# A change to a kernel

A Trainium2 kernel in Tile. Each change is traced through the code before it is run; then its result is given, and at the end why.

## The inputs

From the reference program:

~~~python
D_MODEL = 1024
BATCH = 1
SEQ = 512
DEPTH = 2
N_GROUPS = 4
GROUP_HEADS = 4
GROUP_WIDTH = D_MODEL // N_GROUPS
HEAD_DIM = GROUP_WIDTH // GROUP_HEADS
MIX_WIDTH = N_GROUPS * GROUP_WIDTH
CONV_WIDTH = 3
RWKV_DECAY_RANK = 64
RWKV_ICLR_RANK = 64
RWKV_GATE_RANK = 128
RWKV_GN_EPS = 64e-5
RET_CHUNK = 128
MLA_Q_RANK = 384
MLA_KV_RANK = 128
MLA_NOPE = 64
MLA_ROPE = 32
MLA_V = 64
ATTN_BLOCK = 128
D_FF = 2816
ROPE_BASE = 10000.0
NORM_EPS = 1e-6
MAX_POS_OFFSET = 4096
IN_SPLITS = (
    GROUP_WIDTH, GROUP_WIDTH, GROUP_WIDTH,
    GROUP_WIDTH, GROUP_WIDTH, GROUP_WIDTH,
    RWKV_DECAY_RANK, RWKV_DECAY_RANK,
    RWKV_ICLR_RANK, RWKV_ICLR_RANK,
    RWKV_GATE_RANK,
    GROUP_WIDTH, GROUP_WIDTH, GROUP_WIDTH, GROUP_WIDTH,
    MLA_Q_RANK, MLA_KV_RANK + MLA_ROPE,
)
IN_WIDTH = sum(IN_SPLITS)
kernel_name = 'hybrid_parallel_mixer_encoder'
~~~

The reference program's inputs, by name, type and shape:

~~~text
x: float32 [1, 512, 1024]
positions: int32 [1, 512]
ffn1_norm: float32 [2, 1024]
ffn1_w_gate: float32 [2, 1024, 2816]
ffn1_w_up: float32 [2, 1024, 2816]
ffn1_w_down: float32 [2, 2816, 1024]
mix_norm: float32 [2, 1024]
w_in: float32 [2, 1024, 3488]
w_out: float32 [2, 1024, 1024]
conv_w: float32 [2, 3, 256]
rwkv_w0_f: float32 [2, 256]
rwkv_w0_b: float32 [2, 256]
rwkv_w2_f: float32 [2, 64, 256]
rwkv_w2_b: float32 [2, 64, 256]
rwkv_a0_f: float32 [2, 256]
rwkv_a0_b: float32 [2, 256]
rwkv_a2_f: float32 [2, 64, 256]
rwkv_a2_b: float32 [2, 64, 256]
rwkv_g2: float32 [2, 128, 256]
rwkv_k_k: float32 [2, 256]
rwkv_k_a: float32 [2, 256]
rwkv_r_k: float32 [2, 4, 64]
rwkv_lnx_g: float32 [2, 256]
rwkv_lnx_b: float32 [2, 256]
ret_gn_g: float32 [2, 256]
mla_q_a_norm: float32 [2, 384]
mla_q_b: float32 [2, 384, 384]
mla_kv_a_norm: float32 [2, 128]
mla_kv_b: float32 [2, 128, 512]
ffn2_norm: float32 [2, 1024]
ffn2_w_gate: float32 [2, 1024, 2816]
ffn2_w_up: float32 [2, 1024, 2816]
ffn2_w_down: float32 [2, 2816, 1024]
final_norm: float32 [1024]
~~~

## The kernel

This version passes the check below. Parts that the changes do not touch are left out, as marked.

~~~python
import math
from contextlib import ExitStack
import numpy as np
import concourse.bass as bass
import concourse.tile as tile
from concourse import mybir
F32 = mybir.dt.float32
F32R = mybir.dt.float32r
I32 = mybir.dt.int32
AF = mybir.ActivationFunctionType
ALU = mybir.AluOpType
AX = mybir.AxisListType
P = 128
D = 1024
KD = D // P
T = 512
NT = T // P
L = 2
FF = 2816
NF = FF // P
HALF = NF // 2
W = 256
AHEAD = 4000
PIECE = 512
MLA_TAGS = (("mm", "mm", "mm"), ("mm", "mm", "mm"), ("b", "a", "mm"), ("b", "a", "mm"))
H = 4
N = 64
C = 64
NC = T // C
QR = 384
EPS = 1e-6
GN_EPS = 64e-5
C0 = math.exp(-0.5)
CX, CB, CC = 0, 256, 512
RR, RK, RV = 768, 1024, 1280
WD, AD, GD = 1536, 1664, 1792
TQ, TK, TV, TG = 1920, 2176, 2432, 2688
QA, CKV, KR = 2944, 3328, 3456
WOUT = [0, 1, 4, 5, 2, 3, 6, 7]
VEC = {}
def _vec_layout():
    if VEC:
        return VEC["_n"]
    n = 0
    for l in range(L):
        for name, cols in (("ffn1_norm", 8), ("mix_norm", 8), ("ffn2_norm", 8), ("conv0", 2), ("conv1", 2),
                           ("conv2", 2), ("w0_f", 2), ("w0_b", 2), ("a0_f", 2), ("a0_b", 2), ("k_k", 2),
                           ("k_a", 2), ("r_k", 2), ("ret_gn", 2), ("qa_norm", 3), ("kv_norm", 1)):
            VEC[(name, l)] = n
            n += cols
    VEC[("final_norm", 0)] = n
    n += 8
    VEC["_n"] = n
    return n
CON = {}
def _consts():
    p = np.arange(P)
    parts = []
    def add(name, a):
        a = np.asarray(a, np.float32).reshape(P, -1)
        CON[name] = (sum(x.shape[1] for x in parts), a.shape[1])
        parts.append(a)
    add("ident", np.eye(P))
    add("hm2", np.stack([p < 64, p >= 64], 1))
# ... lines 65 to 71 left out
    for par in range(2):
        f = [row <= i64, row < i64]
        b = [row >= i64, row > i64]
        add(f"gm{par}", np.concatenate((f + b[::-1]) if par == 0 else (f[::-1] + b), 1))
    add("nm", np.concatenate([row < i64, row > i64], 1))
    t = np.arange(T)
# ... lines 78 to 92 left out
    for tt in range(NT):
        j = (tt % 2) * P + p
        e = (256 - j) if tt < 2 else j
        kd[:, tt, :] = N ** -0.5 * np.exp(e[:, None] * lg[None])
    add("kd", kd)
    c = np.concatenate(parts, 1)
    big = []
    u = np.arange(384)
    for h in range(H):
        big.append(N ** -0.5 * np.exp(lg[h] * np.abs(u[None] - 128 - p[:, None])))
    qd = np.zeros((P, 2, T))
    for j in range(2):
        for e in range(2):
            ex = np.where(t < 256, 256 - t, t - 256)
            qd[64 * e:64 * e + 64, j] = np.exp(ex * lg[2 * j + e])[None]
    big.append(qd.reshape(P, -1))
    return c.astype(np.float32), np.concatenate(big, 1).astype(np.float32)
_consts()
class K:
    NV, NFS = 19, 23
    def __init__(self, ctx, tc, I, out, dbg=None):
        self.ctx, self.tc, self.nc, self.I, self.out = ctx, tc, tc.nc, I, out
        self.dbg = dbg or {}
    def dump(self, name, ap):
        if name in self.dbg:
            self.nc.sync.dma_start(self.dbg[name], ap)
    def setup(self):
        tc, nc, I = self.tc, self.nc, self.I
        e = self.ctx.enter_context
        self.per = e(tc.tile_pool(name="per", bufs=1))
        self.ring = e(tc.tile_pool(name="ring", bufs=2))
        self.tmp = e(tc.tile_pool(name="tmp", bufs=2))
        self.psp = e(tc.tile_pool(name="ps", bufs=2, space=bass.MemoryType.PSUM))
        self.dr = e(tc.tile_pool(name="dr", bufs=2, space=bass.MemoryType.DRAM))
        per = self.per
        self.vec = per.tile([P, _vec_layout()], F32, name="vec")
        nc.sync.dma_start(self.vec, I["vec"])
        warm = self.tmp.tile([P, 1], F32, name="warm", bufs=1)
        nc.vector.memset(warm, 0.0)
        nc.scalar.activation(warm, warm, AF.Copy, scale=1.0)
        self.x = [self.ft(f"x{d}") for d in range(KD)]
        first = self.ring.tile([P, 2048], F32, name="w_raw", tag="w_raw", bufs=2)
        self.first = first
        for d in range(KD):
            nc.sync.dma_start(self.x[d], I["xT"][:, d, :])
            if d in (0, 3):
                q = 512 * (d // 3)
                nc.sync.dma_start(first[:, q:q + 512], I["gu1"][0, 0][:, q:q + 512])
        nc.sync.dma_start(first[:, 1024:2048], I["gu1"][0, 0][:, 1024:2048])
        self.con_t = per.tile([P, I["con"].shape[1]], F32, name="con_t")
        nc.sync.dma_start(self.con_t, I["con"])
        self.rc = per.tile([P, T], F32, name="rc")
        self.rs = per.tile([P, T], F32, name="rs")
        self.mt = per.tile([P, T], F32, name="mt")
    def vt(self, name, shape=(P, 2, T), dt=F32):
        return self.per.tile(list(shape), dt, name=name, tag="v", bufs=self.NV)
    def ft(self, name, shape=(P, T), dt=F32):
        return self.per.tile(list(shape), dt, name=name, tag="f", bufs=self.NFS)
    def ht(self, name, shape=(P, 2, T), dt=F32):
        return self.per.tile(list(shape), dt, name=name, tag="h", bufs=KD)
    def ps(self, name, tag, shape=(P, T)):
        return self.psp.tile(list(shape), F32, name=name, tag=tag, bufs={"mm": 3, "a": 2, "b": 3}[tag])
    def con(self, name):
        a, n = CON[name]
        return self.con_t[:, a:a + n]
    def v(self, name, l, j=0):
        c = VEC[(name, l)] + j
        return self.vec[:, c:c + 1]
    def rope_tables(self):
        nc, V, A = self.nc, self.nc.vector, self.nc.scalar
        M = 1.5 * 2.0 ** 23
        pos_i = self.ft("pos_i", dt=I32)
        nc.sync.dma_start(pos_i, self.I["pos"].partition_broadcast(P)[:, 0, :])
        pos = self.ft("pos")
        V.tensor_copy(pos, pos_i)
# ... lines 168 to 170 left out
        for key, dst in (("rc", self.rc), ("rs", self.rs), ("mt", self.mt)):
            a, _ = CON[key]
            col = lambda i: self.con_t[:, a + i:a + i + 1]
            ang = self.ft("ang")
            V.tensor_scalar(ang, pos, col(0), None, ALU.mult)
            kk = self.ft("kk")
            V.tensor_scalar(kk, ang, 1.0 / (2 * math.pi), col(1), ALU.mult, ALU.add)
            V.tensor_scalar(kk, kk, M, M, ALU.add, ALU.subtract)
            V.scalar_tensor_tensor(ang, kk, -c1, ang, ALU.mult, ALU.add)
            V.scalar_tensor_tensor(ang, kk, -c2, ang, ALU.mult, ALU.add)
            V.tensor_scalar(ang, ang, col(2), lim, ALU.add, ALU.min)
            V.tensor_scalar(ang, ang, -lim, None, ALU.max)
            A.activation(dst, ang, AF.Sin, scale=col(3))
    def rsqrt(self, out, ss, n, scale, eps, who="r", op=ALU.add):
        V = self.nc.vector
        v = self.tmp.tile([P, 16], F32, name="rq_v", tag="rq_v" + who)[:, :n]
        t = self.tmp.tile([P, 16], F32, name="rq_t", tag="rq_t" + who)[:, :n]
        r = self.tmp.tile([P, 16], F32, name="rq_r", tag="rq_r" + who)[:, :n]
        V.tensor_scalar(v, ss, scale, eps, ALU.mult, op)
        V.tensor_scalar(r.bitcast(I32), v.bitcast(I32), 1, None, ALU.logical_shift_right)
        V.tensor_scalar(r.bitcast(I32), r.bitcast(I32), -1.0, float(0x5f3759df), ALU.mult, ALU.add)
        for i in range(3):
            V.tensor_tensor(t, r, r, ALU.mult)
            V.scalar_tensor_tensor(t, t, -0.5, v, ALU.mult, ALU.mult)
            V.scalar_tensor_tensor(out if i == 2 else r, t, 1.5, r, ALU.add, ALU.mult)
    def bcast(self, ps, nat):
        for tt in range(NT):
            m = self.nc.tensor.matmul(ps[:, P * tt:P * tt + P], nat[:, tt:tt + 1].to_broadcast([P, P]),
                                      self.con("ident"), start=True, stop=True)
        return m
    def bcast2(self, ps, src, t):
        nc = self.nc
        nc.vector.tensor_copy(t.rearrange("p (t h n) -> p t h n", t=NT, h=2),
                              src.unsqueeze(3).to_broadcast([P, NT, 2, N]))
        for tt in range(NT):
            nc.tensor.transpose(ps[:, P * tt:P * tt + P], t[:, P * tt:P * tt + P], self.con("ident"))
    def norm_part(self, d, gain, l, square=True):
        nc, V, A = self.nc, self.nc.vector, self.nc.scalar
        x = self.x[d]
        if d == 0:
            self.acc = self.ft("acc")
            self.xh, self.xl, self.xo = [], [], []
        if gain == "final_norm":
            self.norm_square(d, True)
            o = self.ft("o")
            A.activation(o, x, AF.Copy, scale=self.v(gain, 0, d))
            self.xo.append(o)
            return
        hl = self.ht(f"xg{d}", dt=F32R)
        g = self.v(gain, l, d)
        A.activation(hl[:, 0], x, AF.Copy, scale=g)
        V.scalar_tensor_tensor(hl[:, 1], x, g, hl[:, 0].bitcast(F32), ALU.mult, ALU.subtract)
        self.xh.append(hl[:, 0])
        self.xl.append(hl[:, 1])
        if square:
            self.norm_square(d)
    def norm_square(self, d, last=False):
        nc, A, x = self.nc, self.nc.scalar, self.x[d]
        if d == 0:
            A.activation(self.acc, x, AF.Square)
        else:
            self.sq = self.ft("sq")
            A.activation(self.sq, x, AF.Square)
            if d < KD - 1 or not last:
                nc.gpsimd.tensor_tensor(self.acc, self.acc, self.sq, ALU.add)
    def norm_sum(self, last=False):
        nc = self.nc
        acc = self.acc
        ps = self.ps("st", "a")
        for i, a in enumerate((acc, self.sq)[:1 + last]):
            for tt in range(NT):
                c = NT * i + tt
                m = nc.tensor.matmul(ps[:, c:c + 1], a[:, P * tt:P * tt + P], self.con("ones"), start=True, stop=True)
        rn = self.tmp.tile([P, NT], F32, name="rn", tag="rn")
        ss = ps[:, 0:NT]
        if last:
            ss = self.tmp.tile([P, NT], F32, name="ss", tag="m_s2", bufs=1)
            nc.vector.tensor_copy(ss, ps[:, 0:NT])
            nc.vector.tensor_tensor(ss, ps[:, NT:2 * NT], ss, ALU.add)
        self.rsqrt(rn, ss, NT, 1.0 / D, EPS)
        self.rn = rn
        return m
    def norm_spread(self, last=False):
        nc, V = self.nc, self.nc.vector
        pb = self.ps("pb", "a")
        m = self.bcast(pb, self.rn)
        rb = self.tmp.tile([P, T], F32, name="rb", tag="rb", bufs=1)
        (nc.scalar.copy if last else V.tensor_copy)(rb, pb)
        self.rb, self.pb = rb, pb
        return m
    def split(self, raw, n, piece=1024):
        hi = self.ring.tile([P, 1152], F32R, name="w_hi", tag="w_hi", bufs=2)[:, :n]
        lo = self.ring.tile([P, 1152], F32R, name="w_lo", tag="w_lo", bufs=2)[:, :n]
        with self.tc.high_priority(offset=AHEAD):
            for a in range(0, n, piece):
                s = slice(a, min(a + piece, n))
                self.split_hi = self.nc.scalar.copy(hi[:, s], raw[:, s])
                self.nc.vector.tensor_tensor(lo[:, s], raw[:, s], hi[:, s].bitcast(F32), ALU.subtract)
        return hi, lo
    def load(self, src, n):
        raw = self.ring.tile([P, 2048], F32, name="w_raw", tag="w_raw", bufs=2)[:, :n]
        self.nc.sync.dma_start(raw, src)
        return raw
    def mm3(self, ps, hi, lo, xh, xl, start, stop):
        T_ = self.nc.tensor
        T_.matmul(ps, hi, xh, start=start, stop=False)
        T_.matmul(ps, hi, xl, start=False, stop=False)
        T_.matmul(ps, lo, xh, start=False, stop=stop)
    def ffn(self, l, which, then, between=None):
        nc, V, A = self.nc, self.nc.vector, self.nc.scalar
        wgu, wdn = self.I[f"gu{which}"], self.I[f"dn{which}"]
        for half in range(2):
            gh, gl = [], []
            for f in range(HALF):
                raw, self.first = self.first, None
                begin = raw is not None
                if raw is None:
                    raw = self.load(wgu[l, half * HALF + f], 2048)
                pg = self.ps("pg", "mm")
                pu = self.ps("pu", "b")
                for o, ps in ((0, pg), (1, pu)):
                    hi, lo = self.split(raw[:, 1024 * o:1024 * o + 1024], 1024, 512 if begin else 1024)
                    if begin and o == 1:
                        with self.tc.issue_after(self.split_hi.ins):
                            for d in range(KD):
                                self.norm_square(d)
                    for k in range(KD):
                        self.mm3(ps, hi[:, P * k:P * k + P], lo[:, P * k:P * k + P], self.xh[k], self.xl[k],
                                 k == 0, k == KD - 1)
                if f == 0 and half == 0:
                    self.norm_sum()
                    self.norm_spread()
                    rb = self.rb
                s = self.ft("s")
                V.tensor_tensor(s, pg, rb, ALU.mult)
                A.activation(s, s, AF.Silu)
                g = self.ft("g")
                V.tensor_tensor(g, pu, s, ALU.mult)
                hl = self.vt(f"g{f}", dt=F32R)
                A.copy(hl[:, 0], g)
                V.tensor_tensor(hl[:, 1], g, hl[:, 0].bitcast(F32), ALU.subtract)
                gh.append(hl[:, 0])
                gl.append(hl[:, 1])
            if between is not None:
                between()
                between = None
            for d in range(KD):
                raw = self.load(wdn[l, half, d], HALF * P)
                pd = self.ps("pd", "a")
                for a, b in ((0, 6), (6, HALF)):
                    hi, lo = self.split(raw[:, P * a:P * b], P * (b - a))
                    for k in range(a, b):
                        q = P * (k - a)
                        self.mm3(pd, hi[:, q:q + P], lo[:, q:q + P], gh[k], gl[k], k == 0, k == HALF - 1)
                t = self.ft("t")
                V.scalar_tensor_tensor(t, pd, 0.5, rb, ALU.mult, ALU.mult)
                V.tensor_tensor(self.x[d], self.x[d], t, ALU.add)
                if half == 1:
                    self.norm_part(d, *then)
WIN = {}
WIN_COLS = []
def _win_layout():
    for name, start, n in (("wd", WD, 1), ("ad", AD, 1), ("k", RK, 2), ("r", RR, 2), ("gd", GD, 1),
                           ("ckv", CKV, 1), ("qa", QA, 3), ("tg", TG, 2), ("tq", TQ, 2), ("tk", TK, 2),
                           ("cc", CC, 2), ("cx", CX, 2), ("cb", CB, 2)):
        WIN[name] = (len(WIN_COLS), n)
        for i in range(n):
            WIN_COLS.append(np.arange(start + P * i, start + P * i + P))
_win_layout()
class Mixers:
    def __init__(self, k, l):
        self.k, self.l = k, l
        self.nc, self.tc = k.nc, k.tc
    def run(self):
        k, l, nc = self.k, self.l, self.nc
        self.xs = xs = k.dr.tile([P, KD, T], F32, name="xs")
        for d in range(KD):
            nc.sync.dma_start(xs[:, d], k.x[d])
        self.cache = None
        self.y = [None] * KD
        self.rwkv_in()
        self.rwkv_inverse()
        self.rwkv_bonus()
        self.rwkv_chain()
        self.latents()
        self.retention_in()
        self.conv()
        self.latents_end()
        self.mla_in()
        self.mla(0)
        for j in range(2):
            self.y_split(j, self.yc[j], k.vt(f"ys{j}", dt=F32R))
        self.retention()
        self.rwkv_norm()
        self.x_back()
        self.retention_end()
        self.mla(1)
        self.rwkv_out()
        self.w_out(lambda d: (0, 4))
        self.w_out(lambda d: (4, KD), ("ffn2_norm", l))
    def in_turn(self, calls):
        last = None
        for f, *a in calls:
            if last is None:
                last = f(*a)
            else:
                with self.tc.issue_after(last.ins):
                    last = f(*a)
        return last
    def x_back(self):
        k = self.k
        for d in range(0, KD, 2):
            t = k.vt("x2")
            for i in range(2):
                k.x[d + i] = t[:, i]
                self.nc.sync.dma_start(k.x[d + i], self.xs[:, d + i])
    def proj(self, name, i, mid=None, at=0):
        k, l = self.k, self.l
        idx = WIN[name][0] + i
        if self.cache is None or self.cache[0] != idx // 2:
            n = min(2048, 1024 * len(WIN_COLS) - 2048 * (idx // 2))
            self.cache = (idx // 2, k.load(k.I["win"][l, idx // 2][:, :n], n))
        o = idx % 2
        hi, lo = k.split(self.cache[1][:, 1024 * o:1024 * o + 1024], 1024, PIECE)
        ps = k.ps("pj", "mm")
        for d in range(KD):
            if mid is not None and d == at:
                order = self.tc.issue_after(mid().ins)
                order.__enter__()
            k.mm3(ps, hi[:, P * d:P * d + P], lo[:, P * d:P * d + P], k.xh[d], k.xl[d], d == 0, d == KD - 1)
        if mid is not None:
            order.__exit__(None, None, None)
        return ps
    def proj_nat(self, src, n, dst):
        k, l = self.k, self.l
        half = KD // 2 * n
        if 2 * half <= 2048:
            raw = k.load(src, 2 * half)
            pieces = [k.split(raw[:, half * o:half * o + half], half, 2 * n) for o in range(2)]
        else:
            pieces = [k.split(k.load(src[:, half * o:half * o + half], half), half, 2 * n) for o in range(2)]
        mm = self.nc.tensor.matmul
        for tt in range(NT):
            ps = k.ps("pn", "mm")[:, 0:n]
            sl = slice(P * tt, P * tt + P)
            for d in range(KD):
                hi, lo = pieces[d // 4]
                q = slice(n * (d % 4), n * (d % 4) + n)
                mm(ps, k.xh[d][:, sl], hi[:, q], start=d == 0, stop=False)
                mm(ps, k.xh[d][:, sl], lo[:, q], start=False, stop=False)
                mm(ps, k.xl[d][:, sl], hi[:, q], start=False, stop=d == KD - 1)
            a = 0
            for o, w in dst(tt):
                self.nc.vector.tensor_scalar(o, ps[:, a:a + w], self.rn[:, tt:tt + 1], None, ALU.mult)
                a += w
    def y_split(self, i, y, hl):
        self.nc.scalar.copy(hl[:, 0], y)
        self.nc.vector.tensor_tensor(hl[:, 1], y, hl[:, 0].bitcast(F32), ALU.subtract)
        self.y[i] = hl
    def w_out(self, span, then=None):
        k, l, nc = self.k, self.l, self.nc
        for d in range(KD):
            a, b = span(d)
            raw = k.load(k.I["wo"][l, d][:, P * a:P * b], P * (b - a))
            hi, lo = k.split(raw, P * (b - a))
            ps = k.ps("po", "b" if then is None else "mm")
            for n in range(b - a):
                y = self.y[WOUT[a + n]]
                k.mm3(ps, hi[:, P * n:P * n + P], lo[:, P * n:P * n + P], y[:, 0], y[:, 1], n == 0, n == b - a - 1)
            nc.vector.tensor_tensor(k.x[d], ps, k.x[d], ALU.add)
            if then is not None:
                k.norm_part(d, *then)
    def conv(self):
        k, l, nc, V, A = self.k, self.l, self.nc, self.nc.vector, self.nc.scalar
        us, self.yc = [], []
        for j in range(2):
            ps = self.proj("cc", j)
            c = k.ft("c_c")
            V.tensor_tensor(c, ps, self.rb2, ALU.mult)
            us.append(c)
        for j in range(2):
            ps = self.proj("cx", j)
            V.tensor_tensor(us[j], us[j], ps, ALU.mult)
        for j in range(2):
            uu = us[j]
            y, c = k.ft("c_y"), k.ft("c_b")
            A.activation(y, uu, AF.Copy, scale=k.v("conv1", l, j))
            V.scalar_tensor_tensor(y[:, 1:T], uu[:, 0:T - 1], k.v("conv0", l, j), y[:, 1:T], ALU.mult, ALU.add)
            V.scalar_tensor_tensor(y[:, 0:T - 1], uu[:, 1:T], k.v("conv2", l, j), y[:, 0:T - 1], ALU.mult, ALU.add)
            ps = self.proj("cb", j)
            V.tensor_tensor(c, ps, self.rb, ALU.mult)
            V.tensor_tensor(y, y, c, ALU.mult)
            self.yc.append(y)
            k.dump(f"yconv{j}_{l}", y)
    def retention_in(self):
        k, l, nc, V, A, G = self.k, self.l, self.nc, self.nc.vector, self.nc.scalar, self.nc.gpsimd
        v = [k.ft("ret_v") for _ in range(2)]
        self.rv = lambda tt: v[tt // 2][:, W * (tt % 2):W * (tt % 2) + W]
        self.krn = krn = k.tmp.tile([P, NT, 64], F32, name="krn", bufs=1)
        self.proj_nat(k.I["wtv"][l], W + 32, lambda tt: ((self.rv(tt), W), (krn[:, tt, 0:32], 32)))
        A.copy(krn[:, :, 32:48], krn[:, :, 16:32])
        A.copy(krn[:, :, 48:64], krn[:, :, 0:16])
        rcb, rsb, self.rb2 = k.ft("rcb"), k.ft("rsb"), k.ft("rb2")
        V.tensor_tensor(rcb, k.rc, self.rb, ALU.mult)
        V.tensor_tensor(rsb, k.rs, self.rb, ALU.mult)
        def roped(name, j):
            ps = self.proj(name, j)
            t, raw, sw = k.ft("ro_t"), k.ft("ro_r"), k.ft("ro_s")
            A.copy(raw, ps)
            for b in range(4):
                s = b ^ 1
                nc.sync.dma_start(sw[32 * b:32 * b + 32], raw[32 * s:32 * s + 32])
            V.tensor_tensor(t, ps, rcb, ALU.mult)
            V.tensor_tensor(sw, sw, rsb, ALU.mult)
            V.tensor_tensor(t, t, sw, ALU.add)
            return t
        self.rg = []
        for j in range(2):
            ps = self.proj("tg", j)
            g = k.ft("ret_g")
            V.tensor_tensor(g, ps, self.rb, ALU.mult)
            A.activation(g, g, AF.Silu)
            A.activation(g, g, AF.Copy, scale=k.v("ret_gn", l, j))
            self.rg.append(g)
        self.rq = [roped("tq", j) for j in range(2)]
        self.rk = [roped("tk", j) for j in range(2)]
        A.activation(self.rb2, self.rb, AF.Square)
    def retention(self):
        k, l, nc, V, A, G = self.k, self.l, self.nc, self.nc.vector, self.nc.scalar, self.nc.gpsimd
        mm = nc.tensor.matmul
        q, kk, vv = self.rq, self.rk, self.rv
        kdt, _ = CON["kd"]
        outs = []
        for j in range(2):
            big = k.ring.tile([P, 2048], F32, name="ret_big", tag="w_raw", bufs=2)
            toe = [big[:, 0:384], big[:, 384:768]]
            nc.sync.dma_start(big[:, 0:768], k.I["big"][:, 768 * j:768 * j + 768])
            qd, kn = big[:, 1024:1536], big[:, 1536:2048]
            nc.sync.dma_start(qd, k.I["big"][:, 1536 + T * j:1536 + T * j + T])
            G.tensor_tensor(qd, q[j], qd, ALU.mult)
            pt = k.ps("ret_pt", "mm")
            for tt in range(NT):
                nc.tensor.transpose(pt[:, P * tt:P * tt + P], kk[j][:, P * tt:P * tt + P], k.con("ident"))
            tab = k.con_t[:, kdt:kdt + 16].rearrange("p (t h) -> p t h", h=H)[:, :, 2 * j:2 * j + 2]
            V.tensor_tensor(kn.rearrange("p (t h d) -> p t h d", t=NT, h=2), pt.rearrange("p (t h d) -> p t h d", t=NT, h=2),
                            tab.unsqueeze(3).to_broadcast([P, NT, 2, N]), ALU.mult)
            sps = k.ps("ret_sp", "mm")
            def state(d, s, e):
                h, tt = 2 * j + e, 2 * d + s
                return mm(sps[64 * e:64 * e + 64, N * d:N * d + N], kn[:, P * tt + 64 * e:P * tt + 64 * e + 64],
                          vv(tt)[:, N * h:N * h + N], start=s == 0, stop=s == 1)
            self.in_turn([(state, d, s, e) for d in range(2) for s in range(2) for e in range(2)])
            st = big[:, 768:1024].rearrange("p (d e n) -> p d e n", d=2, e=2)
            for e in range(2):
                r = slice(64 * e, 64 * e + 64)
                G.memset(st[r, :, 1 - e], 0.0)
                V.tensor_copy(st[r, :, e], sps[r, 0:2 * N].rearrange("p (d n) -> p d n", d=2))
            po = k.ps("ret_po", "mm")
            for c in range(2):
                i = slice(256 * c, 256 * c + 256)
                ps, ms = [k.ps("ret_ps", "mm") for _ in range(2)], [k.ft("ret_ms") for _ in range(2)]
                def scores(s, e):
                    r, jt = slice(64 * e, 64 * e + 64), 2 * c + s
                    return mm(ps[e][:, 256 * s:256 * s + 256], kk[j][r, P * jt:P * jt + P], q[j][r, i], start=True, stop=True)
                self.in_turn([(scores, s, e) for s in range(2) for e in range(2)])
                for e in range(2):
                    for s in range(2):
                        V.tensor_tensor(ms[e][:, 256 * s:256 * s + 256], ps[e][:, 256 * s:256 * s + 256],
                                        toe[e][:, 128 - 128 * s:384 - 128 * s], ALU.mult)
                mm(po[:, i], st[:, 1 - c].rearrange("p e n -> p (e n)"), qd[:, i], start=True, stop=False)
                def values(s, e):
                    h, jt = 2 * j + e, 2 * c + s
                    return mm(po[64 * e:64 * e + 64, i], vv(jt)[:, N * h:N * h + N], ms[e][:, 256 * s:256 * s + 256],
                              start=False, stop=s == 1)
                self.in_turn([(values, s, e) for s in range(2) for e in range(2)])
            o, sq = k.ft("ret_o"), k.ft("ret_sq")
            V.tensor_tensor(o, po, self.rg[j], ALU.mult)
            A.activation(sq, po, AF.Square)
            outs.append((o, sq))
        self.ret = outs
    def retention_end(self):
        k, l, nc, V, A, G = self.k, self.l, self.nc, self.nc.vector, self.nc.scalar, self.nc.gpsimd
        mm = nc.tensor.matmul
        outs = self.ret
        sp = k.ps("ret_ss", "mm")
        for j, (_, sq) in enumerate(outs):
            for tt in range(NT):
                c = 8 * j + 2 * tt
                mm(sp[:, c:c + 2], sq[:, P * tt:P * tt + P], k.con("hm2"), start=True, stop=True)
        r = k.tmp.tile([P, 16], F32, name="r8", tag="r8", bufs=1)
        k.rsqrt(r, sp[:, 0:16], 16, 1.0 / N, EPS, "f")
        for j, (o, sq) in enumerate(outs):
# ... lines 563 to 565 left out
            k.dump(f"yret{j}_{l}", o)
            self.y_split(4 + j, o, k.vt(f"ys{4 + j}", dt=F32R))
    def latents(self):
        k, l, nc, V, A, G = self.k, self.l, self.nc, self.nc.vector, self.nc.scalar, self.nc.gpsimd
        mm = nc.tensor.matmul
        def latent(name, n):
            ts, acc = [], None
            for i in range(n):
                ps = self.proj(name, i)
                t = k.ft("m_lat")
                A.activation(t, ps, AF.Copy, scale=k.v("qa_norm" if name == "qa" else "kv_norm", l, i))
                sq = k.ft("m_sq")
                A.activation(sq, ps, AF.Square)
                if acc is not None:
                    G.tensor_tensor(sq, sq, acc, ALU.add)
                acc = sq
                ts.append(t)
            return ts, acc
        self.lat = {"ckv": latent("ckv", 1), "qa": latent("qa", 3)}
    def latents_end(self):
        k, l, nc, V, A, G = self.k, self.l, self.nc, self.nc.vector, self.nc.scalar, self.nc.gpsimd
        mm = nc.tensor.matmul
        def latent(name, n):
            ts, acc = self.lat[name]
            sp = k.ps("m_ss", "mm")
            for tt in range(NT):
                mm(sp[:, tt:tt + 1], acc[:, P * tt:P * tt + P], k.con("ones"), start=True, stop=True)
            ss = k.tmp.tile([P, NT], F32, name="m_s2", tag="m_s2", bufs=1)
            V.tensor_tensor(ss, sp[:, 0:NT], self.rn, ALU.mult)
            V.tensor_tensor(ss, ss, self.rn, ALU.mult)
            f = k.tmp.tile([P, NT], F32, name=f"m_f{name}", bufs=1)
            k.rsqrt(f, ss, NT, 1.0 / (P * n), EPS, "f")
            V.tensor_tensor(f, f, self.rn, ALU.mult)
            return ts, f
        pk = k.ps("m_pkr", "mm")
        for tt in range(NT):
            nc.tensor.transpose(pk[0:64, P * tt:P * tt + P], self.krn[:, tt], k.con("ident"))
        kr = k.ft("m_kr")
        V.tensor_tensor(kr[0:64], pk[0:64], k.mt[0:64], ALU.mult)
# ... lines 605 to 608 left out
        pk = k.ps("m_pk", "mm")
        mm(pk, k.con("krsum")[0:64], kr[0:64], start=True, stop=True)
        self.krr = k.ft("m_krr")
        A.copy(self.krr, pk)
        self.qa, self.fq = latent("qa", 3)
        V.tensor_scalar(self.fq, self.fq, (64 + 32) ** -0.5, None, ALU.mult)
    def mla_in(self):
        k, l, nc, V, A = self.k, self.l, self.nc, self.nc.vector, self.nc.scalar
        mm = nc.tensor.matmul
        ckv, qa = self.ckv, self.qa
        wkv, wq = k.ft("m_wkv"), [k.ft("m_wq") for _ in range(3)]
        nc.sync.dma_start(wkv, k.I["kvb"][l])
        for i in range(3):
            nc.sync.dma_start(wq[i], k.I["qb"][l, i])
        self.mv = v = k.ht("m_v", shape=(P, NT, W))
        for t in range(2):
            pv = k.ps("m_pv", "mm")
            for s in range(2):
                tt = 2 * t + s
                mm(pv[:, W * s:W * s + W], ckv[:, P * tt:P * tt + P], wkv[:, 256:512], start=True, stop=True)
            A.copy(v[:, 2 * t:2 * t + 2].rearrange("p a b -> p (a b)"), pv)
        self.kT, self.qT = [], []
        for j in range(2):
            kT = k.ht("m_kT")
            pk = k.ps("m_pkn", "mm")
            mm(pk, wkv[:, P * j:P * j + P], ckv, start=True, stop=True)
            for e in range(2):
                r, o = slice(64 * e, 64 * e + 64), slice(64 - 64 * e, 128 - 64 * e)
                A.copy(kT[r, e], pk[r])
                V.tensor_copy(kT[o, e], self.krr[o])
            self.kT.append(kT)
        for h in range(H):
            e = h % 2
# ... lines 642 to 644 left out
            if e == 0:
                qT = k.ht("m_qT")
            r, o = slice(64 * e, 64 * e + 64), slice(64 - 64 * e, 128 - 64 * e)
            V.tensor_tensor(qT[o, e], pq[o], k.mt[o], ALU.mult)
            A.copy(qT[r, e], pq[r])
            self.qT.append(qT[:, e])
    def mla(self, j):
        k, l, nc, V, A = self.k, self.l, self.nc, self.nc.vector, self.nc.scalar
        mm = nc.tensor.matmul
        ident = k.con("ident")
        fq, v = self.fq, self.mv
        y = k.ft("m_y")
        pTs = []
        for h in (2 * j, 2 * j + 1):
# ... lines 659 to 662 left out
            for qt in range(NT):
                sl = slice(P * qt, P * qt + P)
                sc = k.ps("m_sc", tag[0])
                mm(sc, qT[:, sl], kT, start=True, stop=True)
                sm = k.tmp.tile([P, 4], F32, name="sm", tag="sm", bufs=3)
                V.tensor_reduce(sm[:, 0:1], sc, AX.X, ALU.max)
                V.tensor_scalar(sm[:, 1:2], sm[:, 0:1], fq[:, qt:qt + 1], -1.0, ALU.mult, ALU.mult)
                p = pp[qt // 2][:, qt % 2]
                A.activation(p, sc, AF.Exp, bias=sm[:, 1:2], scale=fq[:, qt:qt + 1], accum_out=sm[:, 2:3])
                V.reciprocal(sm[:, 3:4], sm[:, 2:3])
                V.tensor_scalar(p, p, sm[:, 3:4], None, ALU.mult)
            pT = [k.ft("m_pT") for _ in range(NT)]
            for kt in range(NT):
                pt = k.ps("m_ptp", tag[1])
                for qt in range(NT):
                    nc.tensor.transpose(pt[:, P * qt:P * qt + P], pp[qt // 2][:, qt % 2, P * kt:P * kt + P], ident)
                (A.copy if kt % 2 else V.tensor_copy)(pT[kt], pt)
            pTs.append(pT)
        po = k.ps("m_po", MLA_TAGS[2 * j + 1][2])
        def values(kt, e):
            o = N * (2 * j + e)
            return mm(po[64 * e:64 * e + 64], v[:, kt, o:o + N], pTs[e][kt], start=kt == 0, stop=kt == NT - 1)
        self.in_turn([(values, kt, e) for kt in range(NT) for e in range(2)])
        (A.copy if j else V.tensor_copy)(y, po)
        k.dump(f"ymla{j}_{l}", y)
        self.y_split(6 + j, y, k.vt(f"ys{6 + j}", dt=F32R))
    def rwkv_in(self):
        k, l, nc, V, A, G = self.k, self.l, self.nc, self.nc.vector, self.nc.scalar, self.nc.gpsimd
        mm = nc.tensor.matmul
        c4 = lambda ap: ap.rearrange("p (a b t) -> p a b t", b=2, t=C)
        KQ = self.KQ = {(d, j): k.vt(f"KQ{d}{j}", shape=(P, 4, 4, C)) for d in range(2) for j in range(2)}
        KB = self.KB = {(d, j): k.vt(f"KB{d}{j}", shape=(P, 4, 4, C)) for d in range(2) for j in range(2)}
        own = lambda t: t[:, :, 0::3, :]
        oth = lambda t: t[:, :, 1:3, :]
        Pd = self.Pd = k.tmp.tile([P, 2, 2, NC], F32, name="Pd", bufs=1)
        w2 = k.ft("w2")
        nc.sync.dma_start(w2, k.I["w2a2"][l])
        lr = k.vt("wd_ad")
        wd, ad = lr[:, 0], lr[:, 1]
        pw = self.proj("wd", 0)
        pa = self.proj("ad", 0, k.norm_sum, 0)
        kt = k.vt("rk_k")
        pk = self.proj("k", 0, k.norm_spread, 2)
        self.rn, self.rb = k.rn, k.rb
        V.tensor_tensor(wd, pw, self.rb, ALU.mult)
        A.activation(wd, wd, AF.Tanh)
        V.tensor_tensor(ad, pa, self.rb, ALU.mult)
        V.tensor_tensor(kt[:, 0], pk, self.rb, ALU.mult)
        ka1 = k.tmp.tile([P, 2], F32, name="ka1", tag="ka1", bufs=1)
        c = VEC[("k_a", l)]
        V.tensor_scalar(ka1, k.vec[:, c:c + 2], -1.0, 1.0, ALU.mult, ALU.add)
        pk = self.proj("k", 1)
        V.tensor_tensor(kt[:, 1], pk, self.rb, ALU.mult)
        sig = [(k.vt("sg"), k.vt("a")) for _ in range(2)]
        for o, src, tag, n in ((0, wd, "b", "w0_"), (1, ad, "a", "a0_")):
            for j in range(2):
                ps = [k.ps("ps_wa", tag) for _ in range(2)]
                def rank(d):
                    row = slice(64 * d, 64 * d + 64)
                    a = W * o + P * j
                    return mm(ps[d], w2[row, a:a + P], src[row], start=True, stop=True)
                self.in_turn([(rank, d) for d in range(2)])
                for d in range(2):
# ... lines 726 to 728 left out
        for d in range(2):
            sg, X = sig[d][0], k.vt("X")
            for j in range(2):
                if d == 0:
                    G.memset(X[:, j, T - 1:T], 0.0)
                    V.tensor_tensor_scan(X[:, j, 0:T - 1][:, ::-1], sg[:, j, 1:T][:, ::-1], m, 0.0, ALU.add, ALU.mult)
                else:
                    G.memset(X[:, j, 0:1], 0.0)
                    V.tensor_tensor_scan(X[:, j, 1:T], sg[:, j, 0:T - 1], m, 0.0, ALU.add, ALU.mult)
# ... lines 738 to 750 left out
        r = k.tmp.tile([P, 16], F32, name="kk_r", tag="kk_r", bufs=1)
# ... lines 752 to 782 left out
        ps = self.proj("gd", 0)
# ... lines 784 to 794 left out
    def rwkv_inverse(self):
        k, l, nc, V, A, G = self.k, self.l, self.nc, self.nc.vector, self.nc.scalar, self.nc.gpsimd
        mm = nc.tensor.matmul
        KQ, KB = self.KQ, self.KB
        NR = self.NR = [k.vt(f"NR{d}", shape=(P, 16, C)) for d in range(2)]
# ... lines 800 to 802 left out
            def block(i, q, j, e):
                r, b = slice(64 * e, 64 * e + 64), 2 - q
                return mm(ps[e][64 * q:64 * q + 64, i, j, :], KB[d, j][r, i, b, :], KQ[d, j][r, i, b, :],
                          start=True, stop=True)
# ... lines 807 to 810 left out
        s1 = k.dr.tile([P, 1024], F32, name="s1")
        s2 = k.dr.tile([P, 1024], F32, name="s2")
        s3 = k.dr.tile([P, 1024], F32, name="s3")
# ... lines 814 to 849 left out
        half = lambda name, tags: [k.ps(name, t, (P, 16, 32)) for t in tags]
        ps = half("psY", "ba")
        def left(u, d, q):
            ra, rb = rows(q, d), rows(q, 1 - d)
            return mm(ps[q][rb, u, :], NR[d][ra, u, 32 * (1 - d):32 * (1 - d) + 32], RT[ra, u, :], start=True, stop=True,
                      tile_position=(ra.start, rb.start))
# ... lines 856 to 861 left out
        def right(u, d, q):
            ra, rb = rows(q, d), rows(q, 1 - d)
            return mm(ps2[q][ra, u, :], Y1[rb, u, :], NR[d][rb, u, 32 * (1 - d):32 * (1 - d) + 32], start=True,
                      stop=True, tile_position=(rb.start, ra.start))
# ... lines 866 to 874 left out
    def rwkv_bonus(self):
        k, l, nc, V, A = self.k, self.l, self.nc, self.nc.vector, self.nc.scalar
        mm = nc.tensor.matmul
        rt, ksum = self.rt, self.ksum
        sp = k.ps("bo_ps", "a")
        for j in range(2):
            V.scalar_tensor_tensor(rt[:, j], rt[:, j], k.v("r_k", l, j), ksum[:, j], ALU.mult, ALU.mult)
            for tt in range(NT):
                o = 4 * tt + 2 * j
                mm(sp[:, o:o + 2], rt[:, j, P * tt:P * tt + P], k.con("hm2"), start=True, stop=True)
        self.bon = k.tmp.tile([P, 16], F32, name="bon", bufs=1)
        A.copy(self.bon, sp[:, 0:16])
    def rwkv_chain(self):
        k, l, nc, V, A, G = self.k, self.l, self.nc, self.nc.vector, self.nc.scalar, self.nc.gpsimd
        mm = nc.tensor.matmul
# ... lines 890 to 894 left out
        SD = k.vt("Sd", shape=(P, 2, 2, 2, 2, N))
        SC = k.tmp.tile([P, 2, 2, N], F32, name="Sc", bufs=1)
        Pm = k.tmp.tile([P, 2, NC, 2, 2], F32, name="Pm", bufs=1)
# ... lines 898 to 907 left out
            def scores(d, j, e):
                r = slice(64 * e, 64 * e + 64)
                return mm(pg[e][:, d, j], kb(d, j)[r], kq(d, j)[r], start=True, stop=True)
# ... lines 911 to 928 left out
            def from_values(h, d):
                return mm(zy[d][hu[d], head(h)], Gm[hv[d], h % 2, d, h // 2, hu[d]], VU[d][hv[d], head(h)],
                          start=i == 0 and h == 0, stop=h == H - 1)
# ... lines 932 to 934 left out
            def solve(h, d):
                return mm(zy[d][hu[d], head(h)], NR[d][hu[d], 4 * ip[d] + h, :], Zs[d][hu[d], head(h)], start=True, stop=True)
# ... lines 937 to 946 left out
                def state(j, d, e):
                    o = head(2 * j + e)
                    return mm(pS[d][64 * e:64 * e + 64, j], wk[d][:, 2, o], VU[d][:, o], start=i == 0, stop=True,
                              skip_group_check=True)
# ... lines 951 to 963 left out
            def outputs(h, d):
                return mm(zy[d][hv[d], head(h)], Gm[:, h % 2, d, h // 2, hv[d]], VU[d][:, head(h)],
                          start=i == 0 and h == 0, stop=h == H - 1)
# ... lines 967 to 975 left out
    def rwkv_norm(self):
        k, l, nc, V, A, G = self.k, self.l, self.nc, self.nc.vector, self.nc.scalar, self.nc.gpsimd
# ... lines 978 to 983 left out
        for g, (t0, step) in enumerate(((1, 1), (0, 3))):
            tts = slice(t0, t0 + step + 1, step)
            yt = Yn[:, tts]
            st = k.tmp.tile([P, 24], F32, name="gn_st", tag="gn_st")
# ... lines 988 to 1004 left out
    def rwkv_out(self):
        k, l, nc = self.k, self.l, self.nc
        ident = k.con("ident")
        py = [k.ps(f"py{j}", "mm") for j in range(2)]
        for yc, t0, step in self.yn:
            for n in range(2):
                o = P * (t0 + n * step)
                for j in range(2):
                    nc.tensor.transpose(py[j][:, o:o + P], yc[:, n, P * j:P * j + P], ident)
        for j in range(2):
            k.dump(f"yrwkv{j}_{l}", py[j])
            self.y_split(2 + j, py[j], k.vt(f"yw{j}", dt=F32R))
def body(tc, I, out, dbg=None, layers=L):
# ... lines 1018 to 1037 left out
    def put(name, l, v):
        v = v.reshape(-1, P).T
        c = VEC[(name, l)]
        vec[:, c:c + v.shape[1]] = v
# ... lines 1042 to 1052 left out
    def ktile(w):
        return w.reshape(w.shape[:-2] + (w.shape[-2] // P, P, w.shape[-1])).swapaxes(-3, -2)
# ... lines 1055 to 1087 left out
def kernel(**inputs):
# ... lines 1089 to 1092 left out
    I = {k: nc.dram_tensor(k, v.shape, mybir.dt.from_np(v.dtype), kind="ExternalInput").ap()
         for k, v in arrays.items()}
    out = nc.dram_tensor("out", (P, KD, T), F32, kind="ExternalOutput").ap()
# ... lines 1096 to 1101 left out
~~~

## The check

Each version is built for the chip and then run in the instruction-level simulator with its race detector on. The run must end, and the outputs must be finite and agree with the reference within bounds. A version can fail by a data race, a semaphore race, a deadlock, NaN or inf, wrong values, a read of memory that it has not written, or a refusal by the build. The simulator fills memory that was never written with NaN and refuses most reads of bytes that still belong to an earlier tile. Tile gives a tile its slot at its first write; tiles of one tag take their slots in the order in which the code first writes them, while other ready work may be reordered; a deadlock over slots is found when the kernel is built.

## Change 1, to the kernel above

~~~diff
--- before.py
+++ after.py
@@ -23,6 +23,7 @@
 AHEAD = 4000
 PIECE = 512
 MLA_TAGS = (("mm", "mm", "mm"), ("mm", "mm", "mm"), ("b", "a", "mm"), ("b", "a", "mm"))
+SEVEN = ((3, 5, 7, 9), (1, 3, 5, 7, 9))
 H = 4
 N = 64
 C = 64
@@ -209,7 +210,8 @@
         x = self.x[d]
         if d == 0:
             self.acc = self.ft("acc")
-            self.xh, self.xl, self.xo = [], [], []
+            self.xh, self.xl, self.xo, self.xhl = [], [], [], []
+            self.gain = (gain, l)
         if gain == "final_norm":
             self.norm_square(d, True)
             o = self.ft("o")
@@ -220,6 +222,7 @@
         g = self.v(gain, l, d)
         A.activation(hl[:, 0], x, AF.Copy, scale=g)
         V.scalar_tensor_tensor(hl[:, 1], x, g, hl[:, 0].bitcast(F32), ALU.mult, ALU.subtract)
+        self.xhl.append(hl)
         self.xh.append(hl[:, 0])
         self.xl.append(hl[:, 1])
         if square:
@@ -276,12 +279,112 @@
         T_.matmul(ps, hi, xh, start=start, stop=False)
         T_.matmul(ps, hi, xl, start=False, stop=False)
         T_.matmul(ps, lo, xh, start=False, stop=stop)
+    def sums(self):
+        V, A = self.nc.vector, self.nc.scalar
+        self.T = []
+        gain, l = self.gain
+        for i in range(KD // 2):
+            b = []
+            for d in (i, i + KD // 2):
+                t = self.ft("t_b")
+                A.activation(t, self.x[d], AF.Copy, scale=self.v(gain, l, d))
+                b.append((t[:, 0:256], t[:, 256:512]))
+            (b11, b12), (b21, b22) = b
+            s = [self.ft("t_s") for _ in range(2)]
+            T1, T2, T3, T4 = (t[:, 256 * q:256 * q + 256] for t in s for q in range(2))
+            V.tensor_tensor(T1, b12, b11, ALU.subtract)
+            V.scalar_tensor_tensor(T2, b22, -1.0, T1, ALU.mult, ALU.subtract)
+            V.scalar_tensor_tensor(T3, b22, -1.0, b12, ALU.mult, ALU.subtract)
+            V.tensor_tensor(T4, T2, b21, ALU.add)
+            out = []
+            for t in s:
+                hl = self.vt("T", shape=(P, 2, 2, 256), dt=F32R)
+                t = t.rearrange("p (q t) -> p q t", q=2)
+                A.copy(hl[:, :, 0], t)
+                V.tensor_tensor(hl[:, :, 1], t, hl[:, :, 0].bitcast(F32), ALU.subtract)
+                out += [hl[:, 0], hl[:, 1]]
+            self.T.append(out)
+    def seven(self, src, rb):
+        nc, V, A = self.nc, self.nc.vector, self.nc.scalar
+        Q = 512
+        raw = self.ring.tile([P, 2048], F32, name="w_raw", tag="w_raw", bufs=2)
+        nc.sync.dma_start(raw[:, 0:Q], src[:, 0:Q])
+        nc.sync.dma_start(raw[:, Q:3 * Q], src[:, 2 * Q:4 * Q])
+        nc.sync.dma_start(raw[:, 3 * Q:4 * Q], src[:, Q:2 * Q])
+        w22, w12 = raw[:, 2 * Q:3 * Q], raw[:, 3 * Q:4 * Q]
+        def parts(*srcs):
+            hi = self.ring.tile([P, 1152], F32R, name="w_hi", tag="w_hi", bufs=2)
+            lo = self.ring.tile([P, 1152], F32R, name="w_lo", tag="w_lo", bufs=2)
+            a = 0
+            for t in srcs:
+                z = slice(a, a + t.shape[1])
+                A.copy(hi[:, z], t)
+                V.tensor_tensor(lo[:, z], t, hi[:, z].bitcast(F32), ALU.subtract)
+                a = z.stop
+            return [(hi[:, q:q + Q], lo[:, q:q + Q]) for q in range(0, a, Q)]
+        with self.tc.high_priority(offset=AHEAD):
+            w11, = parts(raw[:, 0:Q])
+            V.tensor_tensor(raw[:, 0:2 * Q], raw[:, 0:2 * Q], raw[:, Q:3 * Q], ALU.subtract)
+            r2, r4 = self.ft("w_s2"), self.ft("w_s4")
+            V.scalar_tensor_tensor(r2, raw[:, 0:Q], -1.0, w22, ALU.mult, ALU.subtract)
+            V.tensor_tensor(r4, w12, r2, ALU.add)
+            S1, S2 = parts(raw[:, Q:2 * Q], r2)
+            S4, S3 = parts(r4, raw[:, 0:Q])
+            w22, w12 = parts(raw[:, 2 * Q:4 * Q])
+        y, x, z = self.ps("f_y", "mm"), self.ps("f_x", "b"), self.ps("f_z", "b")
+        tok = lambda h, j: [t[:, :, 256 * j:256 * j + 256] for t in self.xhl[4 * h:4 * h + 4]]
+        T = lambda n: [t[n - 1] for t in self.T]
+        def product(ps, w, b, start):
+            hi, lo = w
+            for i in range(4):
+                c = slice(P * i, P * i + P)
+                nc.tensor.matmul(ps.rearrange("p (q t) -> p q t", q=2), hi[:, c], b[i], start=start and i == 0,
+                                 stop=False, skip_group_check=True)
+                nc.tensor.matmul(ps[:, 0:256], lo[:, c], b[i][:, 0], start=False, stop=i == 3, skip_group_check=True)
+        def taken(ps):
+            t = self.ft("f_m")
+            A.copy(t, ps)
+            return t
+        product(y, w11, tok(0, 0), True)
+        m1 = taken(y)
+        product(z, S1, T(1), True)
+        m5 = taken(z)
+        product(y, S2, T(2), False)
+        u2 = taken(y)
+        product(z, S4, tok(1, 1), False)
+        product(y, S3, T(3), False)
+        u3 = taken(y)
+        product(x, w12, tok(1, 0), True)
+        product(y, w22, T(4), False)
+        s, g = self.ft("s"), self.ft("g")
+        def fold(o, t):
+            V.tensor_tensor(o, t[:, 0:256], t[:, 256:512], ALU.add)
+        V.tensor_tensor(u2, z, u2, ALU.add)
+        fold(s[:, 256:512], u2)
+        V.tensor_tensor(u3, u3, m5, ALU.add)
+        fold(g[:, 256:512], u3)
+        V.tensor_tensor(m1, x, m1, ALU.add)
+        fold(s[:, 0:256], m1)
+        V.tensor_tensor(s, s, rb, ALU.mult)
+        A.activation(s, s, AF.Silu)
+        A.copy(g[:, 0:256], y[:, 256:512])
+        V.tensor_tensor(g[:, 0:256], y[:, 0:256], g[:, 0:256], ALU.add)
+        V.tensor_tensor(g, g, s, ALU.mult)
+        return g
     def ffn(self, l, which, then, between=None):
         nc, V, A = self.nc, self.nc.vector, self.nc.scalar
         wgu, wdn = self.I[f"gu{which}"], self.I[f"dn{which}"]
         for half in range(2):
             gh, gl = [], []
             for f in range(HALF):
+                if f in SEVEN[half]:
+                    g = self.seven(wgu[l, half * HALF + f], rb)
+                    hl = self.vt(f"g{f}", dt=F32R)
+                    A.copy(hl[:, 0], g)
+                    V.tensor_tensor(hl[:, 1], g, hl[:, 0].bitcast(F32), ALU.subtract)
+                    gh.append(hl[:, 0])
+                    gl.append(hl[:, 1])
+                    continue
                 raw, self.first = self.first, None
                 begin = raw is not None
                 if raw is None:
@@ -311,6 +414,8 @@
                 V.tensor_tensor(hl[:, 1], g, hl[:, 0].bitcast(F32), ALU.subtract)
                 gh.append(hl[:, 0])
                 gl.append(hl[:, 1])
+                if f == 0 and half == 0:
+                    self.sums()
             if between is not None:
                 between()
                 between = None
~~~

### Trace

1. Hunks, in order.
 - `SEVEN`: a constant. It picks f = 3, 5, 7, 9 in half 0 and 1, 3, 5, 7, 9 in half 1.
 - `norm_part`, first hunk: adds the list `self.xhl` and `self.gain = (gain, l)`.
 - `norm_part`, second hunk: appends the whole `hl` tile (tag "h").
 - `sums`: new. It uses tag "f" for `t_b` and `t_s`, and tag "v" for `T`, shape [P, 2, 2, 256].
 - `seven`: new. It uses `w_raw`, two-slot `w_hi`/`w_lo`, tag "f" for `w_s2`, `w_s4`, `f_m`, `s`, `g`, and PSUM tags "mm" (y) and "b" (x, z).
 - `ffn`: a branch to `seven` for the chosen f, and a call of `sums` after f = 0 of half 0.

2. Weight blocks. Write gate as row 1 and up as row 2. Column 1 is k tiles 0-3 and column 2 is k tiles 4-7. The first DMA puts A11 in raw 0:512, the second puts A21 and A22 in 512:1536, and the third puts A12 in 1536:2048. Thus `w22` at 1024:1536 is A22 and `w12` at 1536:2048 is A12. Every column is written before it is read.

3. Does the overlapping subtract spoil its own input? `V.tensor_tensor(raw[:, 0:2 * Q], raw[:, 0:2 * Q], raw[:, Q:3 * Q], ALU.subtract)` reads raw[512+j] as its second source at element j and overwrites that address at element 512+j. The Trainium skill's VectorE page gives fp32 `tensor_tensor` only the 1x mode, so no second port runs half-way ahead. The result is A11-A21 and A21-A22. `w11` was split earlier in code order, so that read is ordered before the overwrite.

4. Algebra. S3 = A11-A21, S1 = A21-A22, r2 = -S3-A22 = A21-A11-A22, and r4 = A12+r2. In `sums`, T1 = b12-b11, T2 = -b22-T1, T3 = -b22-b12, T4 = T2+b21. This is the seven-product scheme with the signs of A12, A22 and B2 flipped. y goes through M1, M1+M6, then +M7, then +A22·T4. z goes through M5, then M5+S4·b22. x holds A12·b21. The sums `z + u2`, `u3 + m5`, `x + m1` and final y are gate right, up right, gate left and up left. They land in s[256:512], g[256:512], s[0:256] and g[0:256]. Values close.

5. Shapes. `product` writes [P, 2, 256] = 512 fp32, one bank. A right half-bank holds hi·lo, and the left half-bank also takes lo·hi. `fold` adds the halves. `b[i][:, 0]` is the high part both for `tok` (axis 1 of `hl`) and for `T` (`hl[:, 0]` is [P, 2, 256]). The first matmul has start and covers the whole bank, so later products add onto set bits. Each V op reading PSUM has only one such input, and `g[:, 0:256]` is first copied to SBUF.

6. Ring order. `parts` fills four `w_hi` tiles over two slots before the products appear in the code. Does that lock? Tile 3 (S4, S3) needs tile 1 (w11) released. The w11 product needs only tile 1, tokens and y. Tile 4 needs tile 2 (S1, S2) released. Those products need T and the copies `m1` and `m5`, none of which needs tile 4. Ready matmuls can proceed while the splits hold for a slot, so no cycle arises here.

7. Tag "f": 23 slots. With x in "f" there are 8 for x, and `seven` holds at most w_s2, w_s4, four f_m, s and g, another 8. `sums` uses four at a time. It fits, with acc and sq beside it.

8. Tag "v": 19 slots (`NV, NFS = 19, 23`), untouched by the diff. How long do the `T` tiles live? `sums` makes 2 per i for i = 0..3, hence 8 tiles. They are read by `T(1)` to `T(4)` in every `seven` call, the last at half 1, f = 9. They therefore hold 8 slots through the whole of half 0, its down projection included.

9. The g tiles. `hl = self.vt(f"g{f}", dt=F32R)` runs for all 11 f. The down loop for each d reads gh[0..10] and gl[0..10], and g0 is last read at d = 7. The d = 0 group needs g10, so all 11 are live together, each a whole slot.

10. First FFN of layer 0. `self.x = [self.ft(f"x{d}") ...]` keeps x in "f". Tag "v" holds 8 + 11 = 19, exactly the limit. Half 1's g0 takes the slot that half 0's g0 leaves after d = 7, which needs nothing from half 1. No lock there.

11. Second FFN of layer 0. `x_back` runs `t = k.vt("x2")` for d = 0, 2, 4, 6 and sets `k.x[d + i] = t[:, i]`. These are 4 "v" tiles. `w_out` then updates `k.x[d]` in place and calls `norm_part` for "ffn2_norm", so x enters this FFN in "v". Before the change the peak was 4 + 11 = 15. Now g0 makes 5, the 8 `T` tiles make 13, and g1 to g6 make 19. g7 (a `seven` tile in half 0) needs a twentieth.

12. Can any of the 19 leave before g7? The x tiles are read and written by `V.tensor_tensor(self.x[d], self.x[d], t, ALU.add)` in the down projection, after g7. The `T` tiles are still read in half 1. g0 to g6 wait for the down projection, and its k = 7 product needs g7 itself. The cycle is closed: g7 waits for a slot, and every holder waits behind g7. Reordering cannot help, since all 23 tiles are needed at once.

13. Could hidden lines rescue it? Parts of `body` are left out, but a rescue would need x copied out of "v" before the FFN, which nothing printed suggests. The `ys`/`yw` tiles end with `w_out` and only add pressure before that.

14. Weighing. The arithmetic, PSUM use, in-place subtract and weight ring close. The "v" count of 4 + 8 + 11 = 23 against 19 fails on every schedule, and it should be met while the build allocates slots. The forecast is a deadlock over slots of tag "v" at g7 in layer 0's second FFN.

Verdict before the run: it deadlocks (chance of passing: 5 in 100).

### Result

The version deadlocked.

~~~text
DeadlockException: Deadlock detected!
Tile g7_6943 (needed by I-6944, InstTensorCopy from kernel.py::383) is waiting for a slot of tag 'v' of pool 'per' (bufs=19); all of that tag's slots are held by T_6284, T_6287, T_6300, T_6303, T_6316, T_6319, T_6332, T_6335, g0_6271, g1_6403, g2_6471, g3_6583, g4_6651, g5_6763, g6_6831, x2_5600, x2_5603, x2_5606, x2_5609.
Tile w_hi_7291 (needed by I-7293, InstTensorCopy from kernel.py::270) is waiting for a slot of tag 'w_hi' (without tag= or offset=, a tile's tag is its name) of pool 'ring' (bufs=2); all of that tag's slots are held by w_hi_7219, w_hi_7266.
Tile w_raw_7382 (needed by I-7383, InstDMACopy from kernel.py::275) is waiting for a slot of tag 'w_raw' (without tag= or offset=, a tile's tag is its name) of pool 'ring' (bufs=2); all of that tag's slots are held by w_raw_7288, w_raw_7335.
If the tiles on a line above must be live at the same time, raise bufs= for their tag or give some of them another tag.
  line 1201, in kernel: with tile.TileContext(nc, schedule_with_timeline_sim=True) as tc:
~~~

## Trying a fix

Steps 11 and 12 found this: tile g7_6943 waits for tag 'v' (bufs=19), held by eight T, g0 to g6 and four x2 tiles. The w_hi and w_raw lines follow from it. `w_out` can return x to tag "f", as in layer 0's first FFN.

~~~diff
--- before.py
+++ after.py
@@ -543,5 +543,7 @@
                 y = self.y[WOUT[a + n]]
                 k.mm3(ps, hi[:, P * n:P * n + P], lo[:, P * n:P * n + P], y[:, 0], y[:, 1], n == 0, n == b - a - 1)
-            nc.vector.tensor_tensor(k.x[d], ps, k.x[d], ALU.add)
+            x = k.x[d] if then is None else k.ft(f"x{d}")
+            nc.vector.tensor_tensor(x, ps, k.x[d], ALU.add)
+            k.x[d] = x
             if then is not None:
                 k.norm_part(d, *then)
~~~

The last `w_out` frees all four x2 tiles, so every later FFN needs 8 + 11 = 19 "v" slots, layer 1 included. Tag "f" takes eight x tiles there, as in the FFN that already scheduled, beside about eight in `seven`. No SBUF is added. The final norm's eight `o` tiles now meet x in "f", 8 + 8 = 16 of its 23 slots. Left-out lines and numerical bounds remain the risk. Chance of passing: 84 in 100.

The patched version passed the check.

The run confirms that moving x to "f" in the last `w_out` removes the shortage of "v" for the check; the patched version was not run on a chip. All of change 1 stays. The patch gives up the in-place update and eight spare "f" slots in the later FFNs. Copying x to "f" before the second FFN would be another place. The forecast on the final norm rests partly on left-out lines of `body`.

## Why change 1 failed

The rule that decides comes from the build's message: a tile waits until a slot of its tag is free, whatever function holds the others. Before the change, the same g line fitted even with x in `v`, since 4 x2 tiles and 11 g tiles make 15.

On a chip. The build stops while the instructions are being ordered, so no program exists and nothing reaches a chip.

The trace in hindsight. The forecast was right, and the cause is the real one. Steps 8 to 12 decided it, and they hold.

One detail of step 6 is false, without effect on the verdict: of the two products of tile 2, S2 waits for the copy `m1`, but neither waits for `m5`. That copy is taken from the S1 product, and it is the later S4 product on z that waits for it.

Step 13 left open whether hidden lines of `body` move x out of `v`; the x2 names among the holders settle that they do not. The message gives no layer, so "layer 0's second FFN" is likely, as the first FFN to follow an `x_back`. The conclusion of step 6, that the weight ring makes no cycle, stands: its waits appear only beside the `v` shortage, and the patched version keeps that ring unchanged.

To carry over. When a change adds tiles to a shared tag that stay live across a whole loop, add up the live tiles of that tag at each call of the function, including callers whose long-lived data has meanwhile moved into that tag. A count that just fits the first call (8 + 11 = 19) can fail the next (4 + 8 + 11 = 23).
